# A change to a kernel

A Trainium2 kernel in raw Bass. Each change is traced through the code before it is run; then its result is given, and at the end why.

## The inputs

From the reference program:

~~~python
D_MODEL = 1024
BATCH = 1
SEQ = 1024
DEPTH = 2
N_META = 16
A_HEADS = 8
HEAD_DIM = 64
A_WIDTH = A_HEADS * HEAD_DIM
KV_RANK = 256
IDX_HEADS = 4
IDX_DIM = 64
TOPK_MAX = 256
Q_BLOCK = 128
ROPE_THETA = 500000.0
ROT_DIM = HEAD_DIM // 4
B_HEADS = 8
B_HEAD_DIM = 64
B_WIDTH = B_HEADS * B_HEAD_DIM
DECAY_LORA = 64
AAA_LORA = 64
MV_LORA = 32
GATE_LORA = 160
GN_EPS = 64e-5
FFN_HIDDEN = 4 * D_MODEL
NORM_EPS = 1e-6
A_COLS = A_WIDTH + KV_RANK + IDX_HEADS * IDX_DIM + IDX_DIM + IDX_HEADS
B_COLS = 3 * B_WIDTH + DECAY_LORA + AAA_LORA + GATE_LORA
IN_COLS = A_COLS + B_COLS
kernel_name = "hymba_dsa_rwkv7_hybrid_trunk"
~~~

The reference program's inputs, by name, type and shape:

~~~text
x: float32 [1, 1024, 1024]
meta_tokens: float32 [16, 1024]
norm_mix_pre: float32 [2, 1024]
norm_mix_post: float32 [2, 1024]
norm_ffn_pre: float32 [2, 1024]
norm_ffn_post: float32 [2, 1024]
w_in: float32 [2, 1024, 2916]
mu_shift: float32 [2, 1824]
kv_norm: float32 [2, 256]
w_uk: float32 [2, 256, 64]
w_uv: float32 [2, 256, 64]
idx_k_norm_g: float32 [2, 64]
idx_k_norm_b: float32 [2, 64]
time_w0: float32 [2, 512]
time_w2: float32 [2, 64, 512]
time_a0: float32 [2, 512]
time_a2: float32 [2, 64, 512]
time_g2: float32 [2, 160, 512]
time_k_k: float32 [2, 512]
time_k_a: float32 [2, 512]
time_r_k: float32 [2, 512]
ln_x_w: float32 [2, 512]
ln_x_b: float32 [2, 512]
w_in_vmix: float32 [1, 1024, 32]
mu_vmix: float32 [1, 32]
time_v0: float32 [1, 512]
time_v2: float32 [1, 32, 512]
w_o: float32 [2, 1024, 1024]
w_up: float32 [2, 1024, 4096]
w_down: float32 [2, 4096, 1024]
~~~

## The kernel

This version passes the check below. Parts that the changes do not touch are left out, as marked.

~~~python
from contextlib import ExitStack, contextmanager
import numpy as np
import concourse.bass as bass
from concourse import mybir
F32 = mybir.dt.float32
I32 = mybir.dt.int32
U8 = mybir.dt.uint8
ALU = mybir.AluOpType
ACT = mybir.ActivationFunctionType
P = 128
D = 1024
KT = D // P
SEQ, META = 1024, 16
T = SEQ + META
DEPTH = 2
SLICES, SW = 3, 348
W = SLICES * SW
CH = 64
NCH = -(-T // CH)
ZW = NCH * CH
HEAD = 64
TOPK = 256
KV = 256
FFN = 4 * D
MT_FFN = FFN // P
QB = 128
NQB = -(-T // QB)
FIRST_SEL = TOPK // QB
NSEL = NQB - FIRST_SEL
RING = 4
NEG = -1.0e30
MASKED = -3.0e38
NORM_EPS, GN_EPS = 1e-6, 64e-5
DECAY = float(np.exp(-0.5))
# ... lines 35 to 45 stand in the diff
PCOL, NP_ = {}, 0
# ... lines 47 to 53 stand in the diff
    CCOL[_name] = NC_
    NC_ += _n
AUX = dict(w2a2=512, g2a=512, g2b=512, uk=2 * P, uv=2 * HEAD, cos=W, sin=W)
ACOL, NA_ = {}, 0
# ... lines 58 to 63 stand in the diff
SEL_W = [min(P * (b + 1), T) for b in range(NQB)]
# ... lines 65 to 71 stand in the diff
X_KK0 = SC0
X_VF0 = X_S0 + 4 * ZW
# ... lines 74 to 76 left out
HSUM, HSPREAD = 4 * HEADS, 4 * P
assert X_VF0 + 3 * T <= Z0 and X_HEADS0 + HSUM + HSPREAD <= ARENA
# ... lines 79 to 87 stand in the diff
QX0 = ATT0 + 4 * P
assert QX0 + P <= Z0
def chunk_buffers():
# ... lines 91 to 96 left out
    at = {}
    for name, n in sizes.items():
        space = next(s for s in spaces if s[0] + n <= s[1])
        at[name] = space[0]
        space[0] += n
    return at
CB = chunk_buffers()
def constants():
    c = np.zeros((P, NC_), np.float32)
    def put(name, a):
        c[:, CCOL[name]:CCOL[name] + a.shape[1]] = a
    i = np.arange(P)
    row, col = np.meshgrid(i, i, indexing="ij")
    same = (row // CH) == (col // CH)
    s, t = row % CH, col % CH
# ... lines 112 to 117 stand in the diff
            rot[h + 8 + j, h + j] = -1.0
            rot[h + j, h + 8 + j] = 1.0
    put("rot", rot)
# ... lines 121 to 135 left out
    cos, sin = np.ones((P, W), np.float32), np.zeros((P, W), np.float32)
# ... lines 137 to 147 left out
class Tally:
    def __init__(self, eng, sems, **credit):
        self.eng, self.sems, self.n, self.i, self.per = eng, sems, dict(credit), None, {}
    def value(self, name, more=0):
        n = self.n[name] + more
        return self.i * self.per.get(name, 0) + n if self.i is not None and self.per.get(name, 0) else n
    def next(self, name, more=1):
        self.n[name] = self.n.get(name, 0) + more
        return self.value(name)
    def skip(self, name, more):
        self.n[name] = self.n.get(name, 0) + more
    @contextmanager
    def loop(self, times, **per):
        start = dict(self.n)
        with self.eng.Fori(0, times) as i:
            self.i, self.per = i, per
            for name in per:
                self.n.setdefault(name, 0)
            yield i
            self.i, self.per = None, {}
        for name, n in self.n.items():
            was = start.get(name, 0)
            assert n - was == per.get(name, 0), (name, n - was, per.get(name, 0))
            self.n[name] = was + times * (n - was)
def trunk(nc, h_in, units, small, params, consts, rope, heads, out):
    with ExitStack() as ctx:
        def sb(name, cols, dt=F32):
            return ctx.enter_context(nc.sbuf_tensor(name, [P, cols], dt))
        arena = sb("arena", ARENA)
        ring = sb("ring", RING * D)
# ... lines 178 to 187 stand in the diff
        v_dram = nc.dram_tensor("vfirst_scratch", (4, P, T), F32, kind="Internal").ap()
        names = (
            "dve_done", "act_done",
            "consts_in", "small_in", "h_loaded", "h_stored", "v_stored", "v_in", "att_stored", "att_in",
            "out_stored",
# ... lines 193 to 202 stand in the diff
            "mean_ready", "gn_sq", "gn_inv", "bonus_in", "bonus_ready", "gate_ready", "gate_out", "spread_ready", "post_used")
        S = {n: ctx.enter_context(nc.semaphore(n)) for n in names}
        landed = [ctx.enter_context(nc.semaphore(f"unit_landed{k}")) for k in range(RING)]
        h_landed = [ctx.enter_context(nc.semaphore(f"h_landed{k}")) for k in range(KT)]
        block = ctx.enter_context(nc.Block())
        def tile(base, k=0, n=W, stride=W):
            return arena[:, base + k * stride:base + k * stride + n]
        def four(base, n, stride=ZW):
            return arena[:, base:base + 4 * stride].rearrange("p (g n) -> p g n", n=stride)[:, :, 0:n]
        def z(j, n=W):
            return tile(Z0, j, n, ZW)
        def thirds(ap):
            return ap.rearrange("p (s n) -> p s n", s=SLICES)
        def banks(b):
            return ps[:, b:b + SLICES, 0:SW]
        def const(name):
            return cst[:, CCOL[name]:CCOL[name] + CONSTS[name]]
        def par(l, name, j=0, n=1):
            c = l * NP_ + PCOL[name] + j
            return prm[:, c:c + n]
        def ax(name, a=0, n=None):
            return aux[:, ACOL[name] + a:ACOL[name] + a + (n or AUX[name] - a)]
        def cb(name, n):
            at = CB[name]
# ... lines 227 to 231 left out
        def over4(ap):
# ... lines 233 to 247 stand in the diff
        val = arena[:, VAL0:VAL0 + NQB * HEAD].rearrange("p (b d) -> p b d", d=HEAD)
        sm = [tile(SM0, j) for j in range(3)]
        pt = [arena[:, PT0 + j * NQB * P:PT0 + (j + 1) * NQB * P].rearrange("p (b q) -> p b q", q=P)
# ... lines 251 to 254 left out
        relu = [arena[:, Z0 + Z_V * ZW + 512 * j:Z0 + Z_V * ZW + 512 * (j + 1)] for j in range(4)]
# ... lines 256 to 264 left out
        def rows(b):
            return min(QB, T - b * QB)
        def slice_(s):
# ... lines 268 to 273 stand in the diff
        selected = range(FIRST_SEL, NQB)
        jrows = lambda b: P if b == packed else QB
        qx = arena[:, QX0:QX0 + P]
# ... lines 277 to 287 left out
        def _(pool):
# ... lines 289 to 295 left out
            for l in range(DEPTH):
                dma(ax("w2a2", 0, NA_ - 2 * W), small[l], "small_in")
                if l:
                    for k in range(KT):
                        pool.wait_ge(S["h_ready"], w.next("h_ready"))
# ... lines 301 to 307 stand in the diff
                for b in range(NQB):
                    n = rows(b)
                    if b == packed - 1:
                        pool.wait_ge(S["mask_ready"], w.next("mask_ready"))
# ... lines 312 to 343 left out
        def _(pe):
            w = Tally(pe, S)
            mm = nc.tensor.matmul
            def project(count, rhs, first, group=1, ready=None):
                tiles_in = max(2, RING // group)
                visits = tiles_in * group // RING
                with w.loop(count // tiles_in, tile_out=tiles_in) as i:
                    for j in range(tiles_in):
                        pe.wait_ge(S["tile_out"], w.next("tile_out"))
                        b = SLICES * (j % 2)
                        for g in range(group):
                            u = j * group + g
                            pe.wait_ge(landed[u % RING], i * (16 * visits) + 16 * ((first + u) // RING + 1))
                            for k in range(KT):
                                if ready:
                                    pe.wait_ge(S[ready[0]], ready[1] + ready[2][k])
                                for s in range(SLICES):
                                    ins = mm(ps[:, b + s, 0:SW],
                                             ring[:, (u % RING) * D + k * P:(u % RING) * D + (k + 1) * P],
                                             rhs(g * KT + k)[:, slice_(s)],
                                             start=(g == 0 and k == 0), stop=(g == group - 1 and k == KT - 1))
                            ins.then_inc(S["unit_done"], 1)
            def norm_sums(count, sq, b=0):
                for k in range(count):
                    pe.wait_ge(S["sq_ready"], w.next("sq_ready"))
                    for s in range(SLICES):
                        ins = mm(ps[:, b + s, 0:SW], const("ones"), sq[k % 2][:, slice_(s)],
                                 start=(k == 0), stop=(k == count - 1))
                    ins.then_inc(S["sq_used"], 1)
            def one(lhs, src, b, wait, done):
                pe.wait_ge(S[wait], w.next(wait))
# ... lines 375 to 383 stand in the diff
                kap, rt, lb, lk = cb4("kap%d" % odd), cb4("rt%d" % odd, CH), cb4("lb", CH), cb4("lk", CH)
                pairs = lambda half: (2 * half, 2 * half + 1)
# ... lines 386 to 453 left out
            pe.wait_ge(S["consts_in"], 32)
# ... lines 455 to 493 stand in the diff
                for u in range(len(jobs) + 3):
                    if u < len(jobs):
                        b, h = jobs[u]
                        n, r = jrows(b), HEAD * (h % 2)
                        if u >= 2:
                            pe.wait_ge(S["sm_ready"], w.next("sm_ready"))
                        for k0 in range(0, SEL_W[b], 512):
                            kn = min(512, SEL_W[b] - k0)
# ... lines 502 to 575 left out
                used = 12 * l
# ... lines 577 to 586 left out
                for g in range(4):
                    pe.wait_ge(S["gn_sq"], w.next("gn_sq"))
                    for s in range(SLICES):
                        ins = mm(ps[0:HEADS, s, 0:SW], head_sum(g), tile(X_KK0, g, W, ZW)[:, slice_(s)],
                                 start=(g == 0), stop=(g == 3))
                ins.then_inc(S["var_ready"], 1)
# ... lines 593 to 599 stand in the diff
                        ins = mm(ps[:, SLICES * (1 - g % 2) + s, 0:SW], const("blockmean"),
                                 tile(X_S0, g, W, ZW)[:, slice_(s)], start=True, stop=True)
                    ins.then_inc(S["bonus_ready"], 1)
                for g in range(4):
                    if g == 0:
                        pe.wait_ge(S["post_used"], used + 7)
# ... lines 606 to 622 left out
                project(KT, lambda k: tile(X_A0, k, W, ZW) if k < 4 else yv(k - 4), base + NZ,
                        ready=("mix_ready", 5 * l, (1, 1, 1, 1, 2, 3, 4, 5)))
                norm_sums(1, [sq_sum])
                norm_sums(KT, sq_at)
                project(MT_FFN, lambda k: tile(U0, k), base + NZ + KT, ready=("u_ready", 2 * KT * l + KT, range(1, KT + 1)))
# ... lines 628 to 631 left out
        def _(act):
# ... lines 633 to 643 stand in the diff
                go(thirds(rstd), banks(b), ACT.Sqrt, bias=eps_norm, scale=1.0 / n).then_inc(S["root_ready"], 1)
            def squares(count, src, sq, n, b=0, ready=False, landed=False):
                for k in range(count):
                    if landed:
                        act.wait_ge(h_landed[k], 16)
                    if ready:
                        act.wait_ge(S["h_ready"], w.next("h_ready"))
                    act.wait_ge(S["sq_used"], w.next("sq_used"))
                    go(sq[k % 2], src(k), ACT.Square).then_inc(S["sq_ready"], 1)
                root(n, b)
            def copies(count, dst, func=ACT.Copy, group=1):
                with w.loop(count // 2, unit_done=2 * group, tile_out=2) as i:
                    for j in range(2):
# ... lines 657 to 669 stand in the diff
                go(cb4("en", CH), cs, ACT.Exp, scale=DECAY).then_inc(S["exp_ready"], 1)
            def act_chunk(w, i, odd, last=False):
# ... lines 672 to 674 left out
                go(cb4("bm"), bank4(5), ACT.Copy, scale=-1.0).then_inc(S["km_out"], 1)
# ... lines 676 to 684 left out
                for ready, dst, b, done in (("w_ready", "x", (0, 1), "w_out"), ("u_mm", "u", (2, 5), "u_out")):
                    for half in range(2):
                        act.wait_ge(S[ready], w.next(ready))
                        go(cb(dst, 512)[:, 256 * half:256 * (half + 1)], ps[:, b[half], 0:256],
                           ACT.Copy).then_inc(S[done], 1)
                act.wait_ge(S["s_ready"], w.next("s_ready", 2))
                go(four(X_Y0, ZW)[:, :, bass.ds(i * CH, CH)], bank4(3, CH), ACT.Copy).then_inc(S["y_out"], 1)
# ... lines 692 to 717 stand in the diff
                        b, h = jobs[u]
                        n = jrows(b)
                        c = 8 * (b % 2) + (0 if b == packed else h)
                        act.wait_ge(S["sm_ready"], w.next("sm_ready"))
                        go(sm[u % 3][0:n, 0:SEL_W[b]], sm[u % 3][0:n, 0:SEL_W[b]], ACT.Exp, scale=-1.0,
                           bias=stat[0:n, 16 + u % 3:17 + u % 3],
                           accum_out=stat[0:n, c:c + 1]).then_inc(S["prob_ready"], 1)
                    if 1 <= u <= len(jobs):
                        b, h = jobs[u - 1]
                        n = jrows(b)
                        for k0, kc in turns(b):
                            act.wait_ge(S["pt_ready"], w.next("pt_ready"))
                            kn = rows(k0 + kc - 1)
# ... lines 731 to 751 left out
                        act.sem_inc(S["att_out"], 1)
# ... lines 753 to 800 left out
                w.skip("sq_used", 1)
                root(D)
# ... lines 803 to 812 stand in the diff
            def normed(l, gain):
                dve.wait_ge(S["root_ready"], w.next("root_ready"))
                do(v.reciprocal(rstd, rstd))
                for k in range(KT):
                    v.scalar_tensor_tensor(tile(U0, k), h_at(k), par(l, gain, k), rstd, ALU.mult, ALU.mult)\
                        .then_inc(S["u_ready"], 1)
# ... lines 819 to 822 left out
                    dve.wait_ge(S["tile_out"], w.next("tile_out"))
# ... lines 824 to 827 left out
            def add_normed(l, src, gain, res):
# ... lines 829 to 831 left out
                for k in range(KT + 1):
                    if k < KT:
                        v.scalar_tensor_tensor(src(k), src(k), par(l, gain, k), rstd, ALU.mult, ALU.mult)\
                            .then_inc(S["dve_done"], 1)
# ... lines 836 to 838 left out
                    else:
                        dve.wait_ge(S["dve_done"], scaled[k - 1])
# ... lines 841 to 862 stand in the diff
                done = []
                for j, b in enumerate(blocks):
                    n, c = rows(b), slice(b - FIRST_SEL, b - FIRST_SEL + 1)
                    if j >= len(junk):
                        dve.wait_ge(S["dve_done"], done[j - len(junk)])
# ... lines 868 to 879 left out
            def bit_step(bit, blocks):
                c = slice(blocks[0] - FIRST_SEL, blocks[-1] - FIRST_SEL + 1)
                shift = const("shifts").bitcast(I32)[:, bass.ds(bit, 1)]
                do(v.scalar_tensor_tensor(trial_i[:, c], ones_i[:, c], shift, best_i[:, c],
                                          ALU.logical_shift_left, ALU.bitwise_or))
                count_ge(blocks)
                do(v.scalar_tensor_tensor(acc_i[:, c], count[:, c], float(TOPK), pos[:, c], ALU.is_ge, ALU.is_equal))
                do(v.scalar_tensor_tensor(best_i[:, c], acc_i[:, c], shift, best_i[:, c],
                                          ALU.logical_shift_left, ALU.bitwise_or))
# ... lines 889 to 939 left out
                v.tensor_tensor(s_, s_, decay, ALU.mult).then_inc(S["s_out"], 1)
# ... lines 941 to 954 left out
                    v.tensor_tensor(m, bank4(1)[:, 2 * half:2 * half + 2], over2(const("inv0")), ALU.mult)\
# ... lines 956 to 961 left out
                    do(v.tensor_tensor(mt, abt, over2(const("inv0t")), ALU.mult))
# ... lines 963 to 982 left out
                    dve_operands(w, i + 1, 1 - odd)
# ... lines 984 to 1055 stand in the diff
                for r in (0, 1):
                    do(v.tensor_copy(qx.rearrange("p (g r q) -> p g r q", g=4, r=2)[HEAD * r:HEAD * (r + 1), :, r],
                                     four(Z0 + Z_Q * ZW, ZW)[HEAD * r:HEAD * (r + 1), :, packed * QB:T]))
                dve.sem_inc(S["attn_in"], 1)
                for u in range(len(jobs) + 2):
                    if u < len(jobs):
# ... lines 1062 to 1068 left out
                        v.tensor_tensor_reduce(sm[u % 3][0:n, 0:k], flat[0:n, c:c + k], mask, -HEAD ** -0.5,
                                               3.0e38, ALU.add, ALU.min, stat[0:n, 16 + u % 3:17 + u % 3])\
                            .then_inc(S["sm_ready"], 1)
                        first, blocks, per_job = {0: (0, [2, 3], 1), 1: (0, [2, 3], 1), 2: (2, [4, 5], 2),
# ... lines 1073 to 1083 stand in the diff
                                make_mask(FIRST_SEL, step)
                        elif b < packed:
                            make_mask(b + 1, h)
                        if b + 1 == packed and h == 7:
                            dve.sem_inc(S["mask_ready"], 1)
# ... lines 1089 to 1104 left out
                dve.sem_inc(S["attn_done"], 1)
# ... lines 1106 to 1134 left out
                    v.tensor_tensor(thirds(kk), thirds(kk), banks(SLICES * (g % 2)), ALU.mult).then_inc(S["kk_out"], 1)
# ... lines 1136 to 1147 left out
                v.tensor_tensor(k4, k4, y4, ALU.mult).then_inc(S["dve_done"], 1)
# ... lines 1149 to 1211 left out
                    dve.wait_ge(S["tile_out"], w.next("tile_out"))
# ... lines 1213 to 1231 left out
        q, c, qi, ki, wi_, r, k, v, xw, xa, xg = _np.split(
            w, [512, 768, 1024, 1088, 1092, 1604, 2116, 2628, 2692, 2756], axis=1)
# ... lines 1234 to 1242 left out
        uk, uv = f["w_uk"][l].reshape(2, P, HEAD), f["w_uv"][l].reshape(2, P, HEAD)
# ... lines 1244 to 1250 left out
        mu = f["mu_shift"][l]
# ... lines 1252 to 1259 left out
    consts, rope = constants()
# ... lines 1261 to 1272 left out
~~~

## The check

Each version is built for the chip and then run in the instruction-level simulator with its race detector on. The run must end, and the outputs must be finite and agree with the reference within bounds. A version can fail by a data race, a semaphore race, a deadlock, NaN or inf, wrong values, a read of memory that it has not written, or a refusal by the build. The simulator fills memory that was never written with NaN and refuses most reads of bytes that still belong to an earlier tile.

## Change 1, to the kernel above

~~~diff
--- before.py
+++ after.py
@@ -35,11 +35,9 @@
 LEVELS = 6
 Z_MISC, Z_KI, Z_QI, Z_C, Z_Q, Z_R, Z_K, Z_V, Z_LORA, Z_XG = 0, 1, 2, 4, 6, 10, 14, 18, 22, 23
 NZ = 24
-NZA = 12
-ORDER = [*range(6), *range(10, 16), *range(6, 10), *range(16, NZ)]
-NQ_T = 4
-BITS_Q = 7
-BITS_Z = 3
+ORDER = [Z_KI, Z_QI, Z_QI + 1, Z_MISC, Z_C, Z_C + 1, *range(Z_Q, NZ)]
+PLAIN = (Z_KI, Z_QI, Z_QI + 1, Z_C, Z_C + 1, *range(Z_Q, Z_Q + 4))
+FOUND = 27
 UNITS = NZ + KT + MT_FFN + KT * (FFN // D)
 PARAMS = dict(mix_pre=8, mix_post=8, ffn_pre=8, ffn_post=8, mu=NZ, kvn=2, ig=1, ib=1,
               w0=4, a0=4, kk=4, ka=4, rk=4, lnw=4, lnb=4, v0=4)
@@ -47,7 +45,7 @@
 for _name, _n in PARAMS.items():
     PCOL[_name] = NP_
     NP_ += _n
-CONSTS = dict(ident=P, ones=P, blockmean=P, rot=P, causal=P, strict=P, inv0=P, inv0t=P,
+CONSTS = dict(ident=P, ones=P, blockmean=P, center=P, rot=P, causal=P, strict=P, inv0=P, inv0t=P,
               levels=(LEVELS - 1) * P, incl=CH, nincl=CH, reset=ZW, shifts=31, eps=2)
 CCOL, NC_ = {}, 0
 for _name, _n in CONSTS.items():
@@ -58,6 +56,13 @@
 for _name, _n in AUX.items():
     ACOL[_name] = NA_
     NA_ += _n
+ITEMS = ("u0", "u1", "center", "u2", "kivar", "rot_qi0", "u3", "rot_qi1", "rot_ki", "u4", "u5", "u6", "csq", "u7", "u8",
+         "key", "val", "u9", "rot_q0", "rot_q1", "u10", "rot_q2", "rot_q3", "u11", "rot_key",
+         *(f"u{n}" for n in range(12, NZ)))
+TRI = {name: n % 2 for n, name in enumerate(ITEMS)}
+TRI_USES = [sum(t == side for t in TRI.values()) for side in range(2)]
+TRI_USE = {name: sum(TRI[m] == TRI[name] for m in ITEMS[:n]) for n, name in enumerate(ITEMS)}
+VIRTUAL = [name for name in ITEMS if name[0] != "u"]
 ARENA = KT * W + MT_FFN * W
 U0, Z0 = 0, KT * W
 SC0 = Z0 + NZ * ZW
@@ -65,7 +70,7 @@
 SC_AT = [sum(SEL_W[FIRST_SEL:b]) for b in range(NQB)]
 TAIL0 = SC0 + sum(SEL_W[FIRST_SEL:])
 HID0 = KT * W
-assert TAIL0 + 1 + W <= ARENA
+assert TAIL0 + 1840 + NZ <= ARENA
 X_S0 = U0
 X_Y0 = Z0 + Z_Q * ZW
 X_A0 = Z0 + Z_QI * ZW
@@ -79,9 +84,9 @@
 MIX0 = Z0 + Z_R * ZW
 H0 = MIX0 + KT * W
 SQ0 = H0 + KT * W
-KEY0 = U0
-VAL0 = KEY0 + W
-SM0 = VAL0 + NQB * HEAD
+KEY0 = Z0 + Z_C * ZW
+VAL0 = Z0 + (Z_C + 1) * ZW
+SM0 = U0
 PT0 = SM0 + 3 * W
 OSB0 = PT0 + 2 * NQB * P
 ATT0 = OSB0 + 4 * P
@@ -112,6 +117,7 @@
     put("ident", (row == col))
     put("ones", np.ones((P, P)))
     put("blockmean", same / HEAD)
+    put("center", (row == col) - same / HEAD)
     rot = np.zeros((P, P), np.float32)
     for h in (0, HEAD):
         for j in range(8):
@@ -178,10 +184,10 @@
         cst = sb("cst", NC_)
         prm = sb("prm", DEPTH * NP_)
         aux = sb("aux", NA_)
-        sel = sb("sel", 8 * NSEL)
-        wi = sb("wi", 4 * NQB)
-        stat = sb("stat", 32)
-        omka = sb("omka", 4)
+        little = sb("little", 7 * NSEL + 4 * NQB + 19 + 4)
+        sel, wi = little[:, 0:7 * NSEL], little[:, 7 * NSEL:7 * NSEL + 4 * NQB]
+        stat = little[:, 7 * NSEL + 4 * NQB:7 * NSEL + 4 * NQB + 19]
+        omka = little[:, 7 * NSEL + 4 * NQB + 19:7 * NSEL + 4 * NQB + 23]
         ps = ctx.enter_context(nc.psum_tensor("ps", [P, 8, 512], F32))
         h_dram = nc.dram_tensor("h_scratch", (KT, P, W), F32, kind="Internal").ap()
         att_dram = nc.dram_tensor("att_scratch", (P, 4, W), F32, kind="Internal").ap()
@@ -193,10 +199,11 @@
             "unit_done",
             "tile_out", "z_ready",
             "sq_ready", "sq_used", "root_ready", "u_ready", "h_ready", "mix_ready", "hid_ready",
-            "rot_in", "rot_ready", "var_ready", "wi_ready",
+            "tri0", "tri1", "virt_done", "stage_in", "omm_ready", "ki_sq", "ki_root", "ki_normed", "csq_ready", "c_root",
+            "c_ready", "turned", "roped", "pool_done", "var_ready", "wi_ready",
             "idx_in", "logit_ready", "relu_ready", "relu_used",
-            "kv_ready", "kv_out", "attn_in", "score_ready", "sm_ready", "prob_ready",
-            "pt_ready", "pt_out", "pv_ready", "osb_ready", "att_out", "mask_ready", "mask_spread", "attn_done", "z_all",
+            "attn_in", "score_ready", "sm_ready", "prob_ready",
+            "pt_ready", "pt_out", "pv_ready", "osb_ready", "att_out", "mask_ready", "mask_spread", "attn_done",
             "lora_in", "lora_ready", "lora_out", "kk_in", "kk_sq", "kk_sums", "kk_max", "kk_inv", "kk_ready", "kk_out", "heads_in",
             "rwkv_in", "scan_ready", "exp_ready", "bd_ready", "gram_ready", "turned_ready", "pairs_ready", "km_out", "m_ready", "mt_ready", "x_ready", "x_out",
             "mx_ready", "w_ready", "w_out", "u_mm", "u_out", "s_ready", "s_out", "y_out", "rwkv_done",
@@ -233,15 +240,18 @@
             return ap.unsqueeze(1).broadcast_to([P, 4, ap.shape[1]])
         ident = const("ident")
         eps_norm, eps_gn = const("eps")[:, 0:1], const("eps")[:, 1:2]
-        stage = arena[:, TAIL0:TAIL0 + 1 + W]
+        stage = arena[:, TAIL0:TAIL0 + W]
         rstd = arena[:, TAIL0:TAIL0 + W]
         junk = [arena[:, TAIL0 + 1048 + 264 * j:TAIL0 + 1048 + 264 * (j + 1)].bitcast(U8) for j in range(3)]
+        omm = arena[:, TAIL0 + 1840:TAIL0 + 1840 + NZ]
         mask01 = arena[:, TAIL0:TAIL0 + 2 * P]
         h_at = lambda k: tile(H0, k)
         mix_at = lambda k: tile(MIX0, k)
         f_at = lambda k: tile(U0, k)
         sq_at = [tile(SQ0, j) for j in range(2)]
         zsq = [z(22), z(23)]
+        ki_sq, ki_rstd, c_rstd = z(20), z(21), z(20)
+        rope_tmp = [z(16), z(17)]
         sq_sum, sq_one = ax("cos", 0, W), ax("cos", W, W)
         res_at = lambda k: tile(HID0, k)
         key = tile(KEY0)
@@ -268,6 +278,20 @@
             return slice(s * SW, (s + 1) * SW)
         logits = [(b, k0, min(512, SEL_W[b] - k0), h) for b in range(FIRST_SEL, NQB)
                   for k0 in range(0, SEL_W[b], 512) for h in range(4)]
+        def tri(name):
+            return S[f"tri{TRI[name]}"]
+        def tri_bank(name):
+            return SLICES * TRI[name]
+        def tri_out(l, name):
+            return l * TRI_USES[TRI[name]] + TRI_USE[name] + 1
+        def virt_at(l, name):
+            return l * len(VIRTUAL) + VIRTUAL.index(name) + 1
+        unit_of = {j: n for n, j in enumerate(ORDER)}
+        shifted_before = lambda n: sum(j not in PLAIN for j in ORDER[:n])
+        NSHIFT = shifted_before(NZ)
+        NLOG = len(logits)
+        logits_of = {5: 16, 6: 16, 7: 16, 8: NLOG - 48}
+        first_logit = {n: sum(logits_of[m] for m in logits_of if m < n) for n in logits_of}
         assert 8 * rows(NQB - 1) == P
         packed = NQB - 1
         jobs = [(b, h) for b in range(packed) for h in range(8)] + [(packed, 7)]
@@ -301,7 +325,32 @@
                         dma(h_dram[k], h_at(k), "h_stored")
                     pool.wait_ge(S["h_stored"], w.next("h_stored", 16 * KT))
                 dma(ax("cos", 0, 2 * W), rope, "small_in")
-                pool.wait_ge(S["z_all"], w.next("z_all"))
+                def add_shifted(n):
+                    dst = z(ORDER[n])[:, 1:W]
+                    pool.wait_ge(S["stage_in"], w.next("stage_in"))
+                    nc.gpsimd.tensor_tensor(dst, dst, stage[:, 0:W - 1], ALU.add).then_inc(S["z_ready"], 1)
+                    w.next("z_ready")
+                def rope_on_pool(name, x, j):
+                    tmp = rope_tmp[j % 2]
+                    pool.wait_ge(S["turned"], w.next("turned"))
+                    nc.gpsimd.tensor_tensor(tmp, tmp, ax("sin"), ALU.mult).then_inc(S["pool_done"], 1)
+                    w.next("pool_done")
+                    nc.gpsimd.tensor_tensor(x, x, ax("cos"), ALU.mult).then_inc(S["pool_done"], 1)
+                    pool.wait_ge(S["pool_done"], w.next("pool_done"))
+                    nc.gpsimd.tensor_tensor(x, x, tmp, ALU.add).then_inc(S["roped"], 1)
+                    w.next("roped")
+                pool.wait_ge(S["small_in"], 32 * (l + 1))
+                add_shifted(3)
+                rope_on_pool("rot_q0", z(Z_Q), 0)
+                rope_on_pool("rot_q1", z(Z_Q + 1), 1)
+                add_shifted(10)
+                rope_on_pool("rot_q2", z(Z_Q + 2), 2)
+                rope_on_pool("rot_q3", z(Z_Q + 3), 3)
+                add_shifted(11)
+                rope_on_pool("rot_key", key, 4)
+                for n in range(12, NZ):
+                    add_shifted(n)
+                pool.wait_ge(S["z_ready"], w.value("z_ready"))
                 if l == 0:
                     for g in range(4):
                         dma(v_dram[g], z(Z_V + g, T), "v_stored")
@@ -375,9 +424,39 @@
                 for s in range(SLICES):
                     ins = mm(ps[:, b + s, 0:SW], lhs, src[:, slice_(s)], start=True, stop=True)
                 ins.then_inc(S[done], 1)
-            def rotate(srcs):
-                for j, src in enumerate(srcs):
-                    one(const("rot"), src, SLICES * (j % 2), "rot_in", "rot_ready")
+            def unit(l, n, extra=()):
+                name, first = f"u{n}", l * UNITS + n
+                r, b = first % RING, tri_bank(name)
+                if tri_out(l, name) > 1:
+                    pe.wait_ge(tri(name), tri_out(l, name) - 1)
+                pe.wait_ge(landed[r], 16 * (first // RING + 1))
+                extra = list(extra)
+                for k in range(KT):
+                    if n == 0:
+                        pe.wait_ge(S["u_ready"], 2 * KT * l + k + 1)
+                    for s in range(SLICES):
+                        ins = mm(ps[:, b + s, 0:SW], ring[:, r * D + k * P:r * D + (k + 1) * P],
+                                 tile(U0, k)[:, slice_(s)], start=(k == 0), stop=(k == KT - 1))
+                    if k == KT - 1:
+                        ins.then_inc(S["unit_done"], 1)
+                    for j in extra[2 * k:2 * k + 2]:
+                        logit(l, j)
+            def logit(l, j):
+                b, k0, kn, h = logits[j]
+                r, n, at = HEAD * (h % 2), rows(b), l * NLOG + j
+                if at >= 2:
+                    pe.wait_ge(S["relu_ready"], at - 1)
+                mm(ps[0:n, 6 + j % 2, 0:kn], z(Z_QI + h // 2)[r:r + HEAD, b * QB:b * QB + n],
+                   z(Z_KI)[r:r + HEAD, k0:k0 + kn], start=True, stop=True).then_inc(S["logit_ready"], 1)
+            def turn(l, name, lhs, src):
+                b = tri_bank(name)
+                if tri_out(l, name) > 1:
+                    pe.wait_ge(tri(name), tri_out(l, name) - 1)
+                for s in range(SLICES):
+                    ins = mm(ps[:, b + s, 0:SW], lhs, src[:, slice_(s)], start=True, stop=True)
+                ins.then_inc(S["virt_done"], 1)
+            def out_of(l, name):
+                pe.wait_ge(tri(name), tri_out(l, name))
             def pe_chunk(w, odd):
                 bh, kh, vh, m, mt, x, off, km, bm, vm, akt, s_, u_ = (
                     cb4(n) for n in ("bh", "kh", "vh", "m", "mt", "x", "off", "km", "bm", "vm", "akt", "s", "u"))
@@ -455,39 +534,72 @@
             for l in range(DEPTH):
                 base = l * UNITS
                 norm_sums(KT, sq_at)
-                project(NZA, lambda k: tile(U0, k), base, ready=("u_ready", 2 * KT * l, range(1, KT + 1)))
+                unit(l, 0)
+                unit(l, 1)
+                out_of(l, "u0")
+                turn(l, "center", const("center"), z(Z_KI))
+                unit(l, 2)
+                pe.wait_ge(S["ki_sq"], l + 1)
+                turn(l, "kivar", const("blockmean"), ki_sq)
                 pe.wait_ge(S["small_in"], 32 * (l + 1))
-                pe.wait_ge(S["tile_out"], w.value("tile_out", 2))
-                one(const("blockmean"), z(Z_KI), 0, "rot_in", "rot_ready")
-                norm_sums(2, zsq, SLICES)
-                one(const("blockmean"), z(20), 0, "rot_in", "var_ready")
-                rotate([z(Z_QI), z(Z_QI + 1), z(Z_KI)])
+                turn(l, "rot_qi0", const("rot"), z(Z_QI))
+                unit(l, 3)
+                turn(l, "rot_qi1", const("rot"), z(Z_QI + 1))
+                pe.wait_ge(S["ki_normed"], l + 1)
+                turn(l, "rot_ki", const("rot"), z(Z_KI))
+                unit(l, 4)
+                pe.wait_ge(S["z_ready"], l * NSHIFT + 1)
                 for b in range(NQB):
                     n = rows(b)
                     ins = nc.tensor.transpose(ps[0:n, 6, 4 * b:4 * b + 4], z(Z_MISC)[64:68, b * QB:b * QB + n],
                                               ident[64:68, 64:68])
                 ins.then_inc(S["wi_ready"], 1)
                 pe.wait_ge(S["idx_in"], w.next("idx_in"))
-                for j, (b, k0, kn, h) in enumerate(logits):
-                    pe.wait_ge(S["relu_ready"], w.next("relu_ready"))
-                    r, n = HEAD * (h % 2), rows(b)
-                    mm(ps[0:n, j % 4, 0:kn], z(Z_QI + h // 2)[r:r + HEAD, b * QB:b * QB + n],
-                       z(Z_KI)[r:r + HEAD, k0:k0 + kn], start=True, stop=True).then_inc(S["logit_ready"], 1)
-                pe.wait_ge(S["relu_ready"], w.value("relu_ready", 4))
-                project(NZ - NZA, lambda k: tile(U0, k), base + NZA)
-                pe.wait_ge(S["tile_out"], w.value("tile_out", 2))
+                unit(l, 5, range(0, 16))
+                unit(l, 6, range(16, 32))
+                pe.wait_ge(S["csq_ready"], l + 1)
+                b = tri_bank("csq")
+                pe.wait_ge(tri("csq"), tri_out(l, "csq") - 1)
+                for k in range(2):
+                    for s in range(SLICES):
+                        ins = mm(ps[:, b + s, 0:SW], const("ones"), zsq[k][:, slice_(s)], start=(k == 0), stop=(k == 1))
+                ins.then_inc(S["virt_done"], 1)
+                unit(l, 7, range(32, 48))
+                unit(l, 8, range(48, NLOG))
+                pe.wait_ge(S["c_ready"], l + 1)
+                b = tri_bank("key")
+                pe.wait_ge(tri("key"), tri_out(l, "key") - 1)
                 for s in range(SLICES):
                     for k in range(2):
-                        mm(ps[:, s, 0:SW], ax("uk", k * P, P), z(Z_C + k)[:, slice_(s)],
-                           start=(k == 0), stop=(k == 1))
+                        ins = mm(ps[:, b + s, 0:SW], ax("uk", k * P, P), z(Z_C + k)[:, slice_(s)],
+                                 start=(k == 0), stop=(k == 1))
+                ins.then_inc(S["virt_done"], 1)
+                c = tri_bank("val")
+                pe.wait_ge(tri("val"), tri_out(l, "val") - 1)
                 for b in range(NQB):
                     n = rows(b)
                     for k in range(2):
-                        ins = mm(ps[0:n, 3 + b // 8, (b % 8) * HEAD:(b % 8 + 1) * HEAD],
+                        ins = mm(ps[0:n, c + b // 8, (b % 8) * HEAD:(b % 8 + 1) * HEAD],
                                  z(Z_C + k)[:, b * QB:b * QB + n], ax("uv", k * HEAD, HEAD),
                                  start=(k == 0), stop=(k == 1))
-                ins.then_inc(S["kv_ready"], 1)
-                rotate([key] + [z(Z_Q + j) for j in range(4)])
+                ins.then_inc(S["virt_done"], 1)
+                unit(l, 9)
+                out_of(l, "u6")
+                turn(l, "rot_q0", const("rot"), z(Z_Q))
+                out_of(l, "u7")
+                turn(l, "rot_q1", const("rot"), z(Z_Q + 1))
+                unit(l, 10)
+                out_of(l, "u8")
+                turn(l, "rot_q2", const("rot"), z(Z_Q + 2))
+                out_of(l, "u9")
+                turn(l, "rot_q3", const("rot"), z(Z_Q + 3))
+                unit(l, 11)
+                out_of(l, "key")
+                turn(l, "rot_key", const("rot"), key)
+                for n in range(12, NZ):
+                    unit(l, n)
+                out_of(l, f"u{NZ - 2}")
+                out_of(l, f"u{NZ - 1}")
                 pe.wait_ge(S["attn_in"], w.next("attn_in"))
                 turned = 0
                 all_out = []
@@ -593,7 +705,7 @@
                 for g in range(4):
                     pe.wait_ge(S["bonus_in"], w.next("bonus_in"))
                     if g == 1:
-                        pe.wait_ge(S["root_ready"], 8 * l + 5)
+                        pe.wait_ge(S["root_ready"], 6 * l + 3)
                     else:
                         pe.wait_ge(S["post_used"], used + (4 if g == 0 else g + 3))
                     for s in range(SLICES):
@@ -633,11 +745,10 @@
             w = Tally(act, S)
             go = nc.scalar.activation
             nc.scalar.sem_inc(S["tile_out"], 2)
-            nc.scalar.sem_inc(S["relu_ready"], 4)
             nc.scalar.sem_inc(S["pt_out"], 2)
             nc.scalar.sem_inc(S["lora_out"], 2)
             nc.scalar.sem_inc(S["y_out"], 1)
-            for name, n in (("tile_out", 2), ("relu_ready", 4), ("pt_out", 2), ("lora_out", 2)):
+            for name, n in (("tile_out", 2), ("pt_out", 2), ("lora_out", 2)):
                 w.skip(name, n)
             def root(n, b=0):
                 act.wait_ge(S["sq_used"], w.value("sq_used", 2))
@@ -657,13 +768,35 @@
                         act.wait_ge(S["unit_done"], w.next("unit_done", group))
                         go(thirds(dst(i * 2 + j)), banks(SLICES * j), func).then_inc(S["tile_out"], 1)
                         w.skip("tile_out", 1)
-            def z_copies(count):
-                with w.loop(count // 2, unit_done=2, tile_out=2, z_ready=2):
-                    for j in range(2):
-                        act.wait_ge(S["unit_done"], w.next("unit_done"))
-                        act.wait_ge(S["z_ready"], w.next("z_ready"))
-                        go(thirds(stage[:, 1:1 + W]), banks(SLICES * j), ACT.Copy).then_inc(S["tile_out"], 1)
-                        w.skip("tile_out", 1)
+            def plain(l, n):
+                name = f"u{n}"
+                act.wait_ge(S["unit_done"], l * UNITS + n + 1)
+                go(thirds(z(ORDER[n])), banks(tri_bank(name)), ACT.Copy).then_inc(tri(name), 1)
+            def shifted(l, n):
+                name, j = f"u{n}", ORDER[n]
+                act.wait_ge(S["unit_done"], l * UNITS + n + 1)
+                go(thirds(z(j)), banks(tri_bank(name)), ACT.Copy, scale=omm[:, j:j + 1])
+                used = l * NSHIFT + shifted_before(n)
+                if used:
+                    act.wait_ge(S["z_ready"], used)
+                go(thirds(stage), banks(tri_bank(name)), ACT.Copy, scale=par(l, "mu", j)).then_inc(tri(name), 1)
+                act.wait_ge(tri(name), tri_out(l, name))
+                act.sem_inc(S["stage_in"], 1)
+            def relus(l, js):
+                for j in js:
+                    b, k0, kn, h = logits[j]
+                    at = l * NLOG + j
+                    act.wait_ge(S["logit_ready"], at + 1)
+                    if at >= 4:
+                        act.wait_ge(S["relu_used"], at - 3)
+                    go(relu[j % 4][0:rows(b), 0:kn], ps[0:rows(b), 6 + j % 2, 0:kn], ACT.Relu).then_inc(S["relu_ready"], 1)
+            def turned_out(l, name, j):
+                act.wait_ge(S["virt_done"], virt_at(l, name))
+                if j >= 2:
+                    act.wait_ge(S["roped"], 5 * l + j - 1)
+                go(thirds(rope_tmp[j % 2]), banks(tri_bank(name)), ACT.Copy).then_inc(tri(name), 1)
+                act.wait_ge(tri(name), tri_out(l, name))
+                act.sem_inc(S["turned"], 1)
             def act_factors(w, i, odd):
                 cs = four(X_S0, ZW)[:, :, bass.ds(i * CH, CH)]
                 go(cb4("ep%d" % odd, CH + 1)[:, :, 1:], cs, ACT.Exp, scale=-DECAY)
@@ -692,26 +825,58 @@
             act.wait_ge(S["consts_in"], 32)
             for l in range(DEPTH):
                 squares(KT, h_at, sq_at, D, ready=l > 0, landed=l == 0)
-                z_copies(NZA)
-                act.wait_ge(S["z_ready"], w.value("z_ready", 1))
                 if l:
                     act.wait_ge(S["h_stored"], 16 * KT * 2)
-                squares(2, lambda k: z(Z_C + k), zsq, KV, SLICES)
-                act.wait_ge(S["var_ready"], w.next("var_ready"))
-                go(thirds(z(21)), banks(0), ACT.Sqrt, bias=eps_norm, scale=1.0).then_inc(S["root_ready"], 1)
-                for j, (b, k0, kn, h) in enumerate(logits):
-                    act.wait_ge(S["logit_ready"], w.next("logit_ready"))
-                    act.wait_ge(S["relu_used"], w.next("relu_used"))
-                    go(relu[j % 4][0:rows(b), 0:kn], ps[0:rows(b), j % 4, 0:kn], ACT.Relu).then_inc(S["relu_ready"], 1)
-                assert ORDER[NZA:NZA + NQ_T] == list(range(Z_Q, Z_Q + NQ_T))
-                copies(NQ_T, lambda k: arena[:, bass.ds(k * ZW + (Z0 + Z_Q * ZW), W)])
-                z_copies(NZ - NZA - NQ_T)
-                act.wait_ge(S["kv_ready"], w.next("kv_ready"))
-                go(thirds(key), banks(0), ACT.Copy).then_inc(S["act_done"], 1)
-                go(val[:, 0:8, :], ps[:, 3, :].rearrange("p (b d) -> p b d", d=HEAD), ACT.Copy)\
-                    .then_inc(S["act_done"], 1)
-                go(val[0:rows(8), 8, :], ps[0:rows(8), 4, 0:HEAD], ACT.Copy).then_inc(S["kv_out"], 1)
-                w.skip("act_done", 2)
+                plain(l, 0)
+                plain(l, 1)
+                act.wait_ge(S["virt_done"], virt_at(l, "center"))
+                go(thirds(z(Z_KI)), banks(tri_bank("center")), ACT.Copy)
+                go(thirds(ki_sq), banks(tri_bank("center")), ACT.Square).then_inc(tri("center"), 1)
+                act.wait_ge(tri("center"), tri_out(l, "center"))
+                act.sem_inc(S["ki_sq"], 1)
+                plain(l, 2)
+                act.wait_ge(S["virt_done"], virt_at(l, "kivar"))
+                go(thirds(ki_rstd), banks(tri_bank("kivar")), ACT.Sqrt, bias=eps_norm, scale=1.0).then_inc(tri("kivar"), 1)
+                act.wait_ge(tri("kivar"), tri_out(l, "kivar"))
+                act.sem_inc(S["ki_root"], 1)
+                act.wait_ge(S["omm_ready"], l + 1)
+                shifted(l, 3)
+                plain(l, 4)
+                relus(l, range(0, 16))
+                plain(l, 5)
+                for k in range(2):
+                    act.wait_ge(tri(f"u{4 + k}"), tri_out(l, f"u{4 + k}"))
+                    go(zsq[k], z(Z_C + k), ACT.Square).then_inc(S["act_done"], 1)
+                act.wait_ge(S["act_done"], w.next("act_done", 2))
+                act.sem_inc(S["csq_ready"], 1)
+                relus(l, range(16, 32))
+                plain(l, 6)
+                act.wait_ge(S["virt_done"], virt_at(l, "csq"))
+                go(thirds(c_rstd), banks(tri_bank("csq")), ACT.Sqrt, bias=eps_norm, scale=1.0 / KV).then_inc(tri("csq"), 1)
+                act.wait_ge(tri("csq"), tri_out(l, "csq"))
+                act.sem_inc(S["c_root"], 1)
+                relus(l, range(32, 48))
+                plain(l, 7)
+                relus(l, range(48, NLOG))
+                plain(l, 8)
+                act.wait_ge(S["virt_done"], virt_at(l, "val"))
+                go(thirds(key), banks(tri_bank("key")), ACT.Copy).then_inc(tri("key"), 1)
+                c = tri_bank("val")
+                go(val[:, 0:8, :], ps[:, c, :].rearrange("p (b d) -> p b d", d=HEAD), ACT.Copy)
+                go(val[0:rows(8), 8, :], ps[0:rows(8), c + 1, 0:HEAD], ACT.Copy).then_inc(tri("val"), 1)
+                plain(l, 9)
+                turned_out(l, "rot_q0", 0)
+                turned_out(l, "rot_q1", 1)
+                shifted(l, 10)
+                turned_out(l, "rot_q2", 2)
+                turned_out(l, "rot_q3", 3)
+                shifted(l, 11)
+                turned_out(l, "rot_key", 4)
+                act.wait_ge(S["roped"], 5 * (l + 1))
+                act.wait_ge(S["relu_used"], NLOG * (l + 1))
+                act.wait_ge(S["c_ready"], l + 1)
+                for n in range(12, NZ):
+                    shifted(l, n)
                 turned = 0
                 for u in range(len(jobs) + 3):
                     if u < len(jobs):
@@ -803,10 +968,9 @@
         @block.vector
         def _(dve):
             v = nc.vector
-            for name, n in (("z_ready", 1), ("sq_used", 2), ("relu_used", 4), ("kk_out", 2),
-                            ("s_out", 2)):
+            for name, n in (("sq_used", 2), ("kk_out", 2), ("s_out", 2)):
                 nc.vector.sem_inc(S[name], n)
-            w = Tally(dve, S, tile_out=2, relu_ready=4, z_ready=1, s_out=2, y_out=1, kk_out=2)
+            w = Tally(dve, S, tile_out=2, s_out=2, y_out=1, kk_out=2)
             def do(ins):
                 ins.then_inc(S["dve_done"], 1)
                 dve.wait_ge(S["dve_done"], w.next("dve_done"))
@@ -841,22 +1005,12 @@
                         v.tensor_tensor(h_at(k - 1), res(k - 1), src(k - 1), ALU.add).then_inc(S["h_ready"], 1)
                 w.skip("h_ready", KT)
                 dve.wait_ge(S["h_ready"], w.value("h_ready"))
-            def z_tile(l, j):
-                dve.wait_ge(S["tile_out"], w.next("tile_out"))
-                dst = arena[:, bass.ds(j * ZW + Z0, W)]
-                do(v.tensor_tensor(dst, stage[:, 0:W], stage[:, 1:1 + W], ALU.subtract))
-                v.scalar_tensor_tensor(dst, dst, prm[:, bass.ds(j + (l * NP_ + PCOL["mu"]), 1)],
-                                              stage[:, 1:1 + W], ALU.mult, ALU.add).then_inc(S["z_ready"], 1)
-                dve.wait_ge(S["z_ready"], w.next("z_ready"))
-            def ropes(tiles_, tmp):
-                dve.sem_inc(S["rot_in"], 1)
-                for j, x in enumerate(tiles_):
-                    if j + 1 < len(tiles_):
-                        dve.sem_inc(S["rot_in"], 1)
-                    dve.wait_ge(S["rot_ready"], w.next("rot_ready"))
-                    do(v.tensor_tensor(thirds(tmp), banks(SLICES * (j % 2)), thirds(ax("sin")), ALU.mult))
-                    do(v.tensor_tensor(x, x, ax("cos"), ALU.mult))
-                    do(v.tensor_tensor(x, x, tmp, ALU.add))
+            def rope(l, name, x, tmp):
+                dve.wait_ge(S["virt_done"], virt_at(l, name))
+                v.tensor_tensor(thirds(tmp), banks(tri_bank(name)), thirds(ax("sin")), ALU.mult).then_inc(tri(name), 1)
+                do(v.tensor_tensor(x, x, ax("cos"), ALU.mult))
+                dve.wait_ge(tri(name), tri_out(l, name))
+                do(v.tensor_tensor(x, x, tmp, ALU.add))
             count, pos, best, cand, trial, acc, one_ = (sel[:, j * NSEL:(j + 1) * NSEL] for j in range(7))
             best_i, cand_i, acc_i, trial_i, ones_i = (a.bitcast(I32) for a in (best, cand, acc, trial, one_))
             def count_ge(blocks):
@@ -984,72 +1138,55 @@
             dve.wait_ge(S["consts_in"], 32)
             for l in range(DEPTH):
                 normed(l, "mix_pre")
-                do(v.memset(stage[:, 0:1], 0.0))
-                assert Z0 + 16 * ZW <= H0
-                with w.loop(6, tile_out=1, dve_done=1, z_ready=1) as i:
-                    z_tile(l, i)
-                with w.loop(6, tile_out=1, dve_done=1, z_ready=1) as i:
-                    z_tile(l, i + Z_R)
+                do(v.tensor_scalar(omm, par(l, "mu", 0, NZ), -1.0, 1.0, ALU.mult, ALU.add))
+                dve.sem_inc(S["omm_ready"], 1)
                 dve.wait_ge(S["small_in"], 32 * (l + 1))
                 if l:
                     dve.wait_ge(S["h_stored"], 16 * KT * 2)
                 do(v.memset(arena[:, Z0:Z0 + NZ * ZW].rearrange("p (k n) -> p k n", n=ZW)[:, :, W:ZW], 0.0))
                 ki = z(Z_KI)
-                dve.sem_inc(S["rot_in"], 1)
-                dve.wait_ge(S["rot_ready"], w.next("rot_ready"))
-                do(v.tensor_tensor(thirds(ki), thirds(ki), banks(0), ALU.subtract))
-                do(v.tensor_tensor(z(20), ki, ki, ALU.mult))
-                dve.sem_inc(S["rot_in"], 1)
-                dve.wait_ge(S["root_ready"], w.next("root_ready", 2))
-                do(v.reciprocal(z(21), z(21)))
-                do(v.scalar_tensor_tensor(ki, ki, par(l, "ig"), z(21), ALU.mult, ALU.mult))
+                rope(l, "rot_qi0", z(Z_QI), rope_tmp[0])
+                dve.wait_ge(S["ki_root"], l + 1)
+                do(v.reciprocal(ki_rstd, ki_rstd))
+                do(v.scalar_tensor_tensor(ki, ki, par(l, "ig"), ki_rstd, ALU.mult, ALU.mult))
                 do(v.tensor_scalar(ki, ki, par(l, "ib"), None, ALU.add))
-                ropes([z(Z_QI), z(Z_QI + 1), ki], z(20))
+                dve.sem_inc(S["ki_normed"], 1)
+                rope(l, "rot_qi1", z(Z_QI + 1), rope_tmp[1])
+                rope(l, "rot_ki", ki, rope_tmp[0])
                 dve.wait_ge(S["wi_ready"], w.next("wi_ready"))
                 do(v.tensor_scalar(wi[:, 0:32], ps[:, 6, 0:32], 1.0 / 16, None, ALU.mult))
                 do(v.tensor_scalar(wi[0:rows(8), 32:36], ps[0:rows(8), 6, 32:36], 1.0 / 16, None, ALU.mult))
                 dve.sem_inc(S["idx_in"], 1)
                 for j, (b, k0, kn, h) in enumerate(logits):
                     n = rows(b)
-                    dve.wait_ge(S["relu_ready"], w.next("relu_ready"))
+                    dve.wait_ge(S["relu_ready"], l * NLOG + j + 1)
                     o, r, c = sc(b)[0:n, k0:k0 + kn], relu[j % 4][0:n, 0:kn], wi[0:n, 4 * b + h:4 * b + h + 1]
                     if h == 0:
                         ins = v.tensor_scalar(o, r, c, None, ALU.mult)
                     else:
                         ins = v.scalar_tensor_tensor(o, r, c, o, ALU.mult, ALU.add)
                     ins.then_inc(S["relu_used"], 1)
-                    dve.wait_ge(S["relu_used"], 4 + l * len(logits) + j + 1)
-                    if j in (8, 12, 16):
-                        part = rstd[:, slice_((j - 8) // 4)]
+                    dve.wait_ge(S["relu_used"], l * NLOG + j + 1)
+                    if j in (34, 37, 40):
+                        if j == 34:
+                            dve.wait_ge(S["c_root"], l + 1)
+                        part = c_rstd[:, slice_((j - 34) // 3)]
                         do(v.reciprocal(part, part))
-                    if j in (20, 24):
-                        k = (j - 20) // 4
-                        do(v.scalar_tensor_tensor(z(Z_C + k), z(Z_C + k), par(l, "kvn", k), rstd, ALU.mult, ALU.mult))
+                    if j in (43, 46):
+                        k = (j - 43) // 3
+                        do(v.scalar_tensor_tensor(z(Z_C + k), z(Z_C + k), par(l, "kvn", k), c_rstd, ALU.mult, ALU.mult))
+                        if k:
+                            dve.sem_inc(S["c_ready"], 1)
                 for b in range(FIRST_SEL, NQB):
                     n = rows(b)
                     d = sc(b)[0:n, b * QB:b * QB + n]
                     do(v.tensor_tensor(d, d, const("causal")[0:n, 0:n], ALU.add))
-                do(v.memset(stage[:, 0:1], 0.0))
                 first_step()
-                with w.loop(BITS_Q, dve_done=3 + NSEL) as i:
+                with w.loop(FOUND, dve_done=3 + NSEL) as i:
                     bit_step(i, selected)
-                w.skip("tile_out", NQ_T)
-                late = NZ - NZA - NQ_T
-                pairs = late // 2
-                with w.loop(pairs - 1, tile_out=2, z_ready=2, dve_done=2 + BITS_Z * (3 + NSEL)) as i:
-                    for j in range(2):
-                        z_tile(l, i * 2 + (NZ - late + j))
-                        for k in range(1 + j):
-                            bit_step(i * BITS_Z + (BITS_Q + j + k), selected)
-                for j in range(2):
-                    z_tile(l, NZ - 2 + j)
-                    for k in range(1 + j):
-                        bit_step(BITS_Q + (pairs - 1) * BITS_Z + j + k, range(FIRST_SEL, 6))
-                dve.sem_inc(S["z_all"], 1)
-                found = BITS_Q + late // 2 * BITS_Z
-                assert BITS_Z == 3 and found + 2 * 6 == 31 and FIRST_SEL == 2
-                dve.wait_ge(S["kv_out"], w.next("kv_out"))
-                ropes([key] + [z(Z_Q + j) for j in range(4)], z(Z_QI))
+                assert (31 - FOUND) % 2 == 0 and FIRST_SEL == 2
+                dve.wait_ge(S["roped"], 5 * (l + 1))
+                dve.wait_ge(S["z_ready"], NSHIFT * (l + 1))
                 do(v.memset(mask01, 0.0))
                 do(v.tensor_copy(mask01[:, P:2 * P], const("causal")))
                 do(v.memset(qx, 0.0))
@@ -1073,11 +1210,10 @@
                                                   3: (3, [6, 7], 1), 4: (3, [6, 7], 1), 5: (5, [8], 1),
                                                   6: (5, [8], 1)}.get(b, (0, [], 1))
                         t = (8 * (b - first) + h) * per_job
-                        start = found if b <= 2 else found - BITS_Z
-                        if blocks and start + t < 31:
-                            for bit in range(start + t, start + t + per_job):
+                        if blocks and FOUND + t < 31:
+                            for bit in range(FOUND + t, FOUND + t + per_job):
                                 bit_step(bit, blocks)
-                        if blocks and start + t == 31:
+                        if blocks and FOUND + t == 31:
                             last_step(blocks)
                         if b < FIRST_SEL:
                             for step in {13: (0, 1, 2), 14: (3, 4), 15: (5, 6)}.get(t, ()):
~~~

### Trace

1. The diff, hunk by hunk.
- Constants: NZA, NQ_T and the BITS names go. ORDER starts KI, QI, QI+1, MISC, C, C+1, then 6..23. PLAIN and FOUND = 27 are new.
- CONSTS gains `center`. ITEMS, TRI, TRI_USE and VIRTUAL number the uses of two PSUM sides, banks 0-2 and 3-5.
- The arena assert covers `omm`; KEY0 and VAL0 move to z(4) and z(5); SM0 moves to U0.
- `sel`, `wi`, `stat`, `omka` become slices of `little`.
- Semaphores: rot_in, rot_ready, kv_ready, kv_out, z_all leave; tri0, tri1, virt_done, stage_in, turned, roped and others arrive.
- `stage` loses its leading column. New aliases are z(16), z(17), z(20), z(21).
- Pool: add_shifted and rope_on_pool.
- PE: unit, logit, turn, out_of replace two `project` calls and `rotate`. `root_ready` target becomes 6l+3.
- ACT: plain, shifted, relus, turned_out replace z_copies, one copies call and squares(2).
- DVE: z_tile and ropes go; rope, omm and a 27-step bit loop come.

2. Space is close, so bytes. Columns: arena 41760, ring 4096, cst 9·128+640+128+1088+31+2 = 3041, prm 184, aux 4008, little 49+36+23 = 108. The sum is 53197 columns, 212788 bytes. The Trainium skill's SBUF page leaves about 208 KiB = 212992. It fits, closely; rounding cst and little up to 32 bytes adds 44. In the arena, TAIL0 = Z0+31376, and 31376+1864 = 33240 is under 33408.

3. Is the token shift the same arithmetic? Old: (prev−cur)·mu+cur. New: ACT writes omm·cur into z and mu·cur into stage; Pool adds `stage[:, 0:W - 1]` to `z(...)[:, 1:W]`. Column 0 gets (1−mu)·cur, as before. PLAIN tiles need mu = 0; the packing lines are left out.

4. Stage reuse: `act.wait_ge(S["z_ready"], used)` with used = 0 for n=3, 1 for n=10, 2 for n=11, 14 for n=23. NSHIFT is 15, so layer 1 n=3 waits 15. Each previous Pool read is complete. In layer 0 n=3 the bytes were rstd; omm_ready follows the last read by `normed`.

5. PSUM sides. PE order is u0, u1, center, u2, kivar, rot_qi0, u3, rot_qi1, rot_ki, u4, u5, u6, csq, u7, u8, key, val, u9 and so on, which matches ITEMS. Side 0 has 19 uses and side 1 has 18. Each write waits tri_out−1. rot_qi0 (index 5) waits for u2 on side 1, which also covers u1, whose output it reads. DVE and ACT share tri0 and tri1, but each use starts only after the previous increment, so increments are serial.

6. Logits: NLOG = 4+4+8+8+8+8+12 = 52, split 16, 16, 16, 4, on banks 6 and 7. Logit 2 waits relu_ready ≥ 1, which frees bank 6. The wi transpose uses bank 6, and `idx_in` orders the DVE read before logit 0. Could the engines block? PE unit 6 needs u4 out, csq needs u5 out, unit 7 needs u6 out after relu 31. DVE at j=34 waits c_root, which ACT posts before relu 32. c_ready comes at j=46, and PE needs it only after logit 51. No cycle appears.

7. Borrowed z tiles: relu lies in z(18..19), released by relu_used 52; z(16) and z(17) by roped 5(l+1); z(20) by c_ready; z(22), z(23) by virt_done of val, which follows csq. h_at reaches into z(17) onward; layer 1 writes wait for `h_stored` at 256. key goes to z(4) only after virt_done for val, so PE has read both C tiles. qx is cleared after z_ready 15(l+1), when every unit has read U0.

8. Bit search: bits 0..26 in the loop; b=0 does 27..30 on blocks 2 and 3, with last_step at t=4; b=2 does two per job, last_step at t=4. Masks at t = 13..15 follow. `stat` reaches index 18 of 19.

9. Now the counters carried by Tally across removed code. relu_ready, relu_used and z_ready credits are gone on both sides. tile_out was advanced 24 per layer on PE, ACT and DVE; now none advances it, so the credit of 2 remains correct. root_ready drops by two per layer, matching 6l+3. act_done stays at 2 per layer through `w.next("act_done", 2)`.

10. What about unit_done? PE still increments it once per unit: `if k == KT - 1: ins.then_inc(S["unit_done"], 1)`, 24 in the z phase. On ACT, the removed z_copies and `copies(NQ_T, ...)` advanced the Tally by 12+4+8 = 24 through `w.loop(..., unit_done=2, ...)`. The new plain and shifted wait on `l * UNITS + n + 1` and never touch `w`. Is there a `w.skip("unit_done", NZ)`? The ACT hunk goes from `shifted(l, n)` straight to `turned = 0`, and no other hunk adds one. Line offsets between hunks agree (657→768, 692→825, 803→968), so nothing is hidden there. UNITS = 24+8+32+32 also leaves no place for an older skip in the unchanged lines.

11. Follow it. The retained `copies` does `act.wait_ge(S["unit_done"], w.next("unit_done", group))`. The mix projection on PE is `project(KT, ..., base + NZ, ...)`, units 24..31, increments 25..32. Its ACT call is among left-out lines, but `copies` is the printed consumer that posts tile_out for such tiles. In layer 0 the Tally begins at 0, so the thresholds are 1, 2, then 3, 4 and so on to 8, where 25..32 are needed. The semaphore already holds 24. ACT therefore passes at once, reads banks 0-2 and 3-5 while PE is accumulating or before it writes, and posts tile_out early. That in turn lets PE overwrite sides.

12. Does anything else hold ACT? PE's matmuls wait on mix_ready and landed, which ACT's wait does not include. The FFN copies are also 24 low, and later layers fall further behind. The PSUM page of the Trainium skill says TensorE writing and ScalarE reading one bank × quadrant at once is a collision error, and this is an unordered pair on the same bytes.

13. Weighing: the new z phase holds together. The first fault met is ACT's unit_done count being short by 24 when the output projection is evacuated in layer 0. It holds on every schedule, because no semaphore orders the read after the matmuls. With the detector on, the forecast is a data race in PSUM between PE's matmul and ACT's copy; wrong values would be the consequence without it.

Verdict before the run: it fails with a data race (chance of passing: 12 in 100).

### Result

The version failed with a data race.

~~~text
PsumBankConflict: PSUM bank conflict (core 0): Activation READ(ps) and the earlier DVE READ(ps) both use PSUM bank 0, partitions 0-31, and nothing orders them: the earlier instruction is DVE instruction #1648 and engine Activation is only synchronized with DVE instructions through #1645.
Prior Instruction I-10834 : DVE TensorScalarPtr wait:S[spread_ready]>=3 out=[dt.float32@arena_set+17056:[[41760, 128], [1, 1044]]] in=[dt.float32@arena_set+17056:[[41760, 128], [1, 1044]], dt.float32@prm_set+82:[[184, 128], [1, 1]], dt.float32@ps_set:[[4096, 128], [512, 3], [1, 348]]] op0=AluOpType.mult reverse0=False op1=AluOpType.mult reverse1=False apply_transpose=False is_tensor_scalar_addr=False is_scalar_tensor_tensor=True is_tensor_tensor_scan=False negate_second_output=False  update:S[post_used]++1
Current Instruction I-7918 : ACT Activation out=[dt.float32@arena_set:R[Activation_tmp_7916][[41760, 128], [1, 1044]]] in=[dt.float32@ps_set:[[4096, 128], [512, 3], [1, 348]], 0, 1, 0] func=ActivationFunctionType.Copy  update:S[tile_out]++1
~~~

## Trying a fix

Steps 10 and 11 found it: ACT's `unit_done` Tally lags 24. Activation I-7918, the `copies` read that posts `tile_out`, passes early and meets DVE I-10834's bank 0 read, synchronized only through #1645 of #1648. The repair must advance the Tally by NZ per layer.

~~~diff
--- before.py
+++ after.py
@@ -878,4 +878,5 @@
                 for n in range(12, NZ):
                     shifted(l, n)
+                w.skip("unit_done", NZ)
                 turned = 0
                 for u in range(len(jobs) + 3):
~~~

With the skip, the first output-projection copy waits for 25 in layer 0 and 121 in layer 1, so it follows PE's matmuls, whose last `mix_ready` wait follows the DVE reads. `tile_out`, `root_ready` and `act_done` already balance, and no space changes. The risk left is a fault that only layer 1 shows, or a wrong value in the new z phase, whose layer 0 ran without a reported race. Chance of passing: 85 in 100.

The patched version passed the check.

The pass confirms the missing 24 and bears out `tile_out`, `root_ready` and `act_done`; the patched version was not run on a chip. The patch cures the fault: the one line restores a count and keeps the whole new z phase, with no extra wait. That PE's last `mix_ready` wait follows the DVE reads rests on left-out DVE lines, and the 121 for layer 1 on left-out ACT calls; both are likely.

## Why change 1 failed

The rule is on the Trainium skill's PSUM page: two engines that access one bank and quadrant at the same time collide, a ScalarE read with a VectorE read included, and colliding reads return mostly wrong data. Before the change the removed `z_copies` and `copies(NQ_T, ...)` advanced the Tally by 12+4+8 per layer. A chip would be harmed where the accesses overlap. ACT would also copy banks before the projection is in them, which follows from the code (not run).

The trace in hindsight. The forecast was right. Step 10 decided it, and step 11 followed it to waits of 1..8 against 25..32. One false step: step 13 names the first race as "between PE's matmul and ACT's copy"; the message names a DVE read and ACT's read of bank 0, earlier, in the post stage. Step 12 quoted only a TensorE write against a ScalarE read, although the same page covers two readers. Step 11 rested on a left-out ACT call, and the message's Copy with `tile_out` confirms it. The space sum of step 2, 212788 bytes, recounts correctly, and the patched version has the same buffers. Its pass also settles, for the simulator, the doubts over the z phase in steps 4 to 8 and the left-out mu packing of step 3.

To carry over. When a change replaces Tally-counted waits by absolute thresholds on a semaphore that later code still counts through the Tally, add up on each engine what the removed calls advanced, and look for a matching skip before the next relative wait.
